# A change to a kernel

A Trainium2 kernel in raw Bass. Each change is traced through the code before it is run; then its result is given, and at the end why.

## The inputs

From the reference program:

~~~python
D_MODEL = 1024
BATCH = 1
SEQ = 512
DEPTH = 1
DEC_BATCH = 8
DEC_SEQ = 16
PAST_LEN = 512
CHUNK = 64
N_HEADS = 8
N_KV_HEADS = 2
HEAD_DIM = 64
GROUP = N_HEADS // N_KV_HEADS
ATT_WIDTH = N_HEADS * HEAD_DIM
KV_WIDTH = N_KV_HEADS * HEAD_DIM
N_IDX_HEADS = 8
IDX_DIM = 64
MAX_TOPK = 256
Q_BLOCK = 128
N_BUCKETS = 32
MAX_DISTANCE = 128
RW_HEADS = 8
RW_HEAD = 64
RW_WIDTH = RW_HEADS * RW_HEAD
DECAY_LORA = 64
AAA_LORA = 64
GATE_LORA = 128
GN_EPS = 64e-5
D_FF = 4 * D_MODEL
NORM_EPS = 1e-6
NEG = -1e30
RW_SPLITS = (RW_WIDTH, RW_WIDTH, RW_WIDTH, DECAY_LORA, AAA_LORA, GATE_LORA)
RW_COLS = sum(RW_SPLITS)
IN_SPLITS = (ATT_WIDTH, KV_WIDTH, KV_WIDTH, N_IDX_HEADS * IDX_DIM, IDX_DIM, N_IDX_HEADS,
             RW_COLS, D_MODEL, D_MODEL)
IN_COLS = sum(IN_SPLITS)
kernel_name = "dsa_rwkv7_gated_streaming_step"
_drawn_inputs = setup_inputs
def setup_inputs(seed: int = 0) -> dict:
    key = jax.random.key(seed)
    keys = iter(jax.random.split(key, 40))
    def nrm(shape, scale):
        return scale * jax.random.normal(next(keys), shape, jnp.float32)
    def unif(shape, lo, hi):
        return jax.random.uniform(next(keys), shape, jnp.float32, lo, hi)
    D = D_MODEL
    return {
        "x_prompt": nrm((BATCH, SEQ, D), 1.0),
        "x_sample": nrm((DEC_BATCH, DEC_SEQ, D), 1.0),
        "cache_k": nrm((DEPTH, DEC_BATCH, PAST_LEN, N_KV_HEADS, HEAD_DIM), 1.0),
        "cache_v": nrm((DEPTH, DEC_BATCH, PAST_LEN, N_KV_HEADS, HEAD_DIM), 1.0),
        "cache_kidx": nrm((DEPTH, DEC_BATCH, PAST_LEN, IDX_DIM), 1.0),
        "state_wkv": nrm((DEPTH, DEC_BATCH, RW_HEADS, RW_HEAD, RW_HEAD), 0.1),
        "state_shift": nrm((DEPTH, DEC_BATCH, 1, RW_COLS), 1.0),
        "rel_bias": nrm((N_BUCKETS, N_HEADS), 0.5),
        "norm1_g": 1.0 + nrm((DEPTH, D), 0.02),
        "w_in": nrm((DEPTH, D, IN_COLS), D ** -0.5),
        "w_att_out": nrm((DEPTH, ATT_WIDTH, D), ATT_WIDTH ** -0.5),
        "mu_shift": unif((DEPTH, RW_COLS), 0.0, 1.0),
        "w0": unif((DEPTH, RW_WIDTH), -6.0, 0.0),
        "w_decay_up": nrm((DEPTH, DECAY_LORA, RW_WIDTH), 0.1),
        "a0": nrm((DEPTH, RW_WIDTH), 0.1),
        "w_a_up": nrm((DEPTH, AAA_LORA, RW_WIDTH), AAA_LORA ** -0.5),
        "w_g_up": nrm((DEPTH, GATE_LORA, RW_WIDTH), GATE_LORA ** -0.5),
        "k_k": 0.85 + nrm((DEPTH, RW_WIDTH), 0.02),
        "k_a": 1.0 + nrm((DEPTH, RW_WIDTH), 0.02),
        "r_k": nrm((DEPTH, RW_HEADS, RW_HEAD), 0.1),
        "lnx_w": 1.0 + nrm((DEPTH, RW_WIDTH), 0.02),
        "lnx_b": nrm((DEPTH, RW_WIDTH), 0.01),
        "w_rw_out": nrm((DEPTH, RW_WIDTH, D), RW_WIDTH ** -0.5),
        "w_out": nrm((DEPTH, D, D), D ** -0.5),
        "norm2_g": 1.0 + nrm((DEPTH, D), 0.02),
        "w_ff1": nrm((DEPTH, D, D_FF), D ** -0.5),
        "w_ff2": nrm((DEPTH, D_FF, D), D_FF ** -0.5),
        "norm_f_g": 1.0 + nrm((D,), 0.02),
    }
def setup_inputs(seed=0):
    import zlib
    import numpy as np
    out = dict(_drawn_inputs(seed))
    spreads = {}
    factors = {'k_k': 8.388,
     'k_a': 2.899,
     'lnx_w': 8.0,
     'lnx_b': 46.39,
     'norm2_g': 3.243,
     'norm_f_g': 9.666,
     'rel_bias': 3.666}
    for name, (base, spread) in spreads.items():
        noise = np.random.default_rng([zlib.crc32(name.encode()), seed]).standard_normal(out[name].shape)
        drawn = base * np.exp(spread * noise) if base else spread * noise
        out[name] = __import__('jax').numpy.asarray(drawn.astype(out[name].dtype))
    for name, factor in factors.items():
        out[name] = (out[name] * factor).astype(out[name].dtype)
    return out
~~~

## The kernel

This version passes the check below. Parts that the changes do not touch are left out, as marked.

~~~python
from contextlib import ExitStack
import numpy as np
import concourse.bass as bass
from concourse import mybir
from concourse.alu_op_type import AluOpType as ALU
F32 = mybir.dt.float32
F32R = mybir.dt.float32r
BF16 = mybir.dt.bfloat16
ACT = mybir.ActivationFunctionType
D, SEQ, NB, DSEQ, PAST = 1024, 512, 8, 16, 512
TS = NB * DSEQ
T = SEQ + TS
# ... lines 13 to 18 stand in the diff
LK = PAST + DSEQ
DFF = 4 * D
TOPK_P, TOPK_S = min(256, SEQ // 4), min(256, LK // 4)
NEG = -1e30
TAKEN = -3e38
EPS, GN_EPS = 1e-6, 64e-5
# ... lines 25 to 50 left out
LINE = 768
MASK_AT = [0, 128, 384, 768, 1280]
# ... lines 53 to 77 left out
def constants():
    i, j = np.arange(P)[:, None], np.arange(P)[None, :]
    c = {}
    c["ident"] = (i == j) * 1.0
# ... lines 82 to 89 left out
CONST_1 = ("ident", "mean_d", "head_sum", "head_mean", "reset")
def e_constants():
    s, t = np.arange(P)[:, None] % HD, np.arange(HD)[None, :]
    out = []
    for block in (HD, DSEQ):
        same = s // block == t // block
# ... lines 96 to 102 left out
E_LT, E_PAIRT, E_MERGE, E_IDENT = 0, 4 * HD, 5 * HD, 10 * HD
# ... lines 104 to 111 left out
def phase(n):
    order = RW_AT[2:] + TILE_Q[1:]
    return divmod(order.index(n), 3) if n in order else (-1, 0)
TILE_AT = [NT - 1] + list(range(NT - 1))
def merges(i):
# ... lines 117 to 122 stand in the diff
    return x.rearrange("p (o c) -> p o c", o=1).to_broadcast([x.shape[0], n, x.shape[1]])
def bias_onehot():
    rel = np.arange(LINE) - LINE_0
    return np.array([[1.0 if bucket(int(r)) == b else 0.0 for r in rel] for b in range(32)])
def spread_masks():
# ... lines 128 to 132 left out
class Lane:
    def __init__(self, eng, own):
        self.eng, self.own, self.counts, self.last = eng, own, {}, None
    def __call__(self, ins, signal=None):
        sem = signal if signal is not None else self.own
        if isinstance(sem, tuple):
            ins.then_inc(sem[0], 1)
            self.last = sem
# ... lines 141 to 144 left out
        self.last = (sem, self.counts[key])
    def settle(self):
        if self.last is not None:
            self.eng.wait_ge(*self.last)
def build(nc, dram):
    base = (nc.sbuf_base + 63) // 64 * 64
    KI = 1024
    def at(name, kib, shape, dt=F32):
        return nc.alloc_sbuf_tensor_at(name, shape, dt, offset=base + int(kib * KI))
# ... lines 154 to 160 left out
    ar = at("ar", 56, [P, 4, NT, 2, P])
# ... lines 162 to 181 left out
    ident, mean_d, head_sum, head_mean = (const1[:, n * P:(n + 1) * P] for n in range(4))
# ... lines 183 to 192 left out
    wi = at("wi", C0 + 12.25, [P, NT, NH])
# ... lines 194 to 200 left out
    W0 = 153
# ... lines 202 to 212 left out
    e1 = at("e1", W0 + 36.75, [P, T])
    sq = at("sq", W0 + 39.25, [P, 2, T])
    rstd = at("rstd", W0 + 44.25, [P, T])
    sq_sum = at("sq_sum", W0 + 31.75, [P, T])
    onehot = at("onehot", W0 + 46.75, [32, LINE])
# ... lines 218 to 225 stand in the diff
    state = at("state", W0 + 30.25, [P, 4, HD])
    s_all = at("s_all", W0 + 31.25, [P, NB, 4, HD])
    from_state, u_eo = at("from_state", W0 + 49, [P, 4, 2, P]), at("u_eo", W0 + 49, [P, 2, NH, HD])
    v_eo = at("v_eo", C0 + 2, [P, 2, 4 * P])
    y_mean, y_tmp = at("y_mean", C0 + 12.25, [P, NT, NH]), at("y_tmp", C0 + 11.25, [P, NH])
    y_var, y_rs = at("y_var", C0 + 10.9375, [P, NT, NH]), at("y_rs", C0 + 11.09375, [P, NT, NH])
# ... lines 232 to 260 left out
    with ExitStack() as ctx:
        def sem(name):
            return ctx.enter_context(nc.semaphore(name))
        acc = ctx.enter_context(nc.psum_tensor("acc", [P, 2, 1024], F32))
        wk = ctx.enter_context(nc.psum_tensor("wk", [P, 4, 512], F32))
        tile_acc = [acc[:, n, A0:A0 + T] for n in range(2)]
        wk_lo = wk[:, 0:2, :].rearrange("p a b -> p (a b)")[:, A0:]
        wk_hi = wk[:, 2:4, :].rearrange("p a b -> p (a b)")[:, A0:]
# ... lines 269 to 295 left out
        inv_t_first, first_turned, inv_first = sem("inv_t_first"), sem("first_turned"), sem("inv_first")
        part_mm, part_set, update_mm, inv_set = sem("part_mm"), sem("part_set"), sem("update_mm"), sem("inv_set")
# ... lines 298 to 324 left out
        def store(eng, dst, src):
            eng.dma_start(dst, src).then_inc(out_done, 16)
            n_out[0] += 1
        block = ctx.enter_context(nc.Block())
        @block.sync
        def _(sp):
            sp.dma_start(const1[:, P:2 * P], dram["const1"][:, P:2 * P]).then_inc(mean_in, 16)
            for dst, name in ((rb, "rel_bias"), (onehot, "onehot")):
                sp.dma_start(dst[:], dram[name]).then_inc(table_in, 16)
            for i in range(4):
                sp.dma_start(xT[:, 2 * i:2 * i + 2, :], dram["xT"][:, 2 * i:2 * i + 2, :]).then_inc(x_in[i], 16)
            sp.dma_start(vec[:], dram["vec"]).then_inc(vec_in, 16)
            for u in range(RAW):
                sp.dma_start(w_raw[:, u, :], dram["w"][u]).then_inc(w_landed[u], 16)
            for dst, src in ((const1[:, 0:P], dram["const1"][:, 0:P]), (const1[:, 2 * P:], dram["const1"][:, 2 * P:]),
                             (shf[:], dram["shift_in"]), (lora[:], dram["lora"]), (gate_up[:], dram["gate_up"]),
                             (wi_mask[:], dram["wi_mask"])):
                sp.dma_start(dst, src).then_inc(const_in, 16)
            def load_units(lo, hi):
                while lo % RAW:
                    sp.wait_ge(w_split, lo - RAW + 1)
                    sp.dma_start(w_raw[:, lo % RAW, :], dram["w"][lo]).then_inc(w_landed[lo % RAW], 16)
                    lo += 1
                with sp.Fori(lo // RAW, hi // RAW) as i:
                    for r in range(RAW):
                        sp.wait_ge(w_split, i * RAW + (r - RAW + 1))
                        sp.dma_start(w_raw[:, r, :], dram["w"][bass.ds(i * RAW + r, 1)].rearrange("u p n -> (u p) n")
                                     ).then_inc(w_landed[r], 16)
                for u in range(hi // RAW * RAW, hi):
                    sp.wait_ge(w_split, u - RAW + 1)
                    sp.dma_start(w_raw[:, u % RAW, :], dram["w"][u]).then_inc(w_landed[u % RAW], 16)
            def load_at(u):
                sp.wait_ge(w_split, u - RAW + 1)
                sp.dma_start(w_raw[:, u % RAW, :], dram["w"][stream_at(u)]).then_inc(w_landed[u % RAW], 16)
            load_units(RAW, U_GATE + 4)
            sp.wait_ge(bonus_set, 4)
            sp.wait_ge(prep_set, 4)
            sp.dma_start(s_all[:].rearrange("p b j d -> p b (j d)"), dram["s_pairs"].rearrange("b p j d -> p b (j d)")
                         ).then_inc(s_landed, 16)
            for n in range(NB // 2):
                sp.wait_ge(s_new_set, n + 1)
# ... lines 366 to 372 stand in the diff
                    sp.wait_ge(fv_mm, NT)
                src = bass.AP(dram["line"].tensor, h * P * LINE + LINE_0 - (SEQ - P), [[LINE - 1, P], [1, SEQ]])
                sp.dma_start(bias_p[:, h, :], src).then_inc(bias_in[h % 4], 16)
            for h in range(NH):
                src = bass.AP(dram["line"].tensor, h * P * LINE + LINE_0 - PAST, [[LINE - 1, DSEQ], [1, LK]])
                sp.dma_start(bias_s[h * DSEQ:(h + 1) * DSEQ, :], src).then_inc(bias_in[4], 16)
            def load_k(b):
                if b >= 2:
                    sp.wait_ge(logit_mm, unit(S_FIRST + b - 2, 2) + 1)
                sp.dma_start(kc[b % 2][:], dram["k_cache"][b]).then_inc(kc_in[b % 2], 16)
            def load_v(b):
                if b >= 2:
                    sp.wait_ge(pv_mm, weighed(S_FIRST + b - 2, True))
                sp.dma_start(vc[b % 2][:], dram["v_cache"][b]).then_inc(vc_in[b % 2], 16)
            sp.wait_ge(s_stored, 16 * NB // 2)
            sp.wait_ge(state_set, 2 * (NT - 1) + 1)
            sp.dma_start(dram["wkv_prompt"], state[:]).then_inc(state_stored, 16)
            for u in range(U_GATE + 4, U_OUT):
                load_at(u)
                d = (u - U_GATE - 5) // 2
                if u == U_GATE + 8:
                    sp.wait_ge(y_mm, NT)
# ... lines 395 to 402 left out
        @block.gpsimd
        def _(pool):
# ... lines 405 to 440 left out
            for i in range(NT):
                pool.wait_ge(pair_set, 4 * i + 2)
                for level in range(merges(i)):
                    n = stage(i, level)
                    if n >= 2:
                        pool.wait_ge(part_mm, 2 * n - 2)
                    m = e_masks[:, E_MERGE + level * HD:E_MERGE + (level + 1) * HD]
                    nc.gpsimd.tensor_tensor(merge[n % 2][:], br[i % 2][:, :, 0, :], over_heads(m, NH), ALU.mult).then_inc(merge_set, 1)
                if i:
                    norm_y(i - 1)
            norm_y(NT - 1)
            def tiles_p(x):
                return x.rearrange("p (n t) -> p n t", n=NT)
# ... lines 454 to 468 left out
        @block.tensor
        def _(pe):
            mm, tr = nc.tensor.matmul, nc.tensor.transpose
            def gemm(u, out, first, last, x_hi, x_lo, k0, slot=None, each=None):
                pe.wait_ge(w_split, u + 1)
                s = u % SPLIT if slot is None else slot
                for b in range(4):
# ... lines 476 to 479 left out
                    for n, (w_, x_) in enumerate(((w_h, x_hi), (w_h, x_lo), (w_l, x_hi))):
                        go, end = first and b == 0 and n == 0, last and b == 3 and n == 2
                        mm(out[:, 0:CUT], w_, x_[:, k0 + b, 0:CUT], start=go, stop=end)
                        done = mm(out[:, CUT:T], w_, x_[:, k0 + b, CUT:T], start=go, stop=end)
                done.then_inc(w_used, 1)
            pe.wait_ge(table_in, 16 * N_TABLE)
            mm(wk_hi[0:NH, 0:CUT], rb[:], onehot[:, 0:CUT], start=True, stop=True)
            mm(wk_hi[0:NH, CUT:LINE], rb[:], onehot[:, CUT:LINE], start=True, stop=True).then_inc(line_mm, 1)
            pe.wait_ge(mean_in, 16)
            for src, sem_, count in ((sq_sum, sum_set, KD - 2), (sq[:, 1, :], sq_ready, KD)):
                pe.wait_ge(sem_, count)
                first = src is sq_sum
                mm(wk_lo[:, 0:CUT], mean_d, src[:, 0:CUT], start=first, stop=not first)
                done = mm(wk_lo[:, CUT:T], mean_d, src[:, CUT:T], start=first, stop=not first)
            done.then_inc(sq_used, 1)
            def score_units(lo, hi):
                for u in range(lo, hi):
# ... lines 497 to 502 left out
                    r = slice(HD * (h % 2), HD * (h % 2) + HD)
                    mm(wk[:, h % 2, 0:P * (q + 1)], qit[r, h // 2, q * P:(q + 1) * P], kit[r, 0:P * (q + 1)],
                       start=True, stop=True).then_inc(sc_mm, 1)
            def sample_steps(lo, hi):
                for b in range(lo, hi):
                    if b < NB:
# ... lines 509 to 514 left out
                        mm(wk_hi[:, 0:CUT], qis[:, b, :], kx[:, b, 0:CUT], start=True, stop=True)
                        mm(wk_hi[:, CUT:PAST], qis[:, b, :], kx[:, b, CUT:], start=True, stop=True)
                        mm(wk_hi[:, PAST:LK], qis[:, b, :], kit[0:HD, SEQ + b * DSEQ:SEQ + (b + 1) * DSEQ],
                           start=True, stop=True).then_inc(ss_mm, 1)
                    if b >= 1:
# ... lines 520 to 523 left out
                        mm(wk_lo[:, 0:CUT], wi_mat[:, c, :], relu_s[:, c % 2, 0:CUT], start=c == 0, stop=c == NB - 1)
                        mm(wk_lo[:, CUT:LK], wi_mat[:, c, :], relu_s[:, c % 2, CUT:LK],
                           start=c == 0, stop=c == NB - 1).then_inc(ss_sum, 1)
            def codes(j):
# ... lines 528 to 534 left out
                js = slice(j * P, (j + 1) * P)
                for cols in (slice(0, CUT), slice(CUT, T)):
                    for half, out in ((slice(0, HD), wk_lo), (slice(HD, P), wk_hi)):
                        done = mm(out[:, cols], lora[half, js], xlora[half, cols], start=True, stop=True)
                done.then_inc(codes_mm, 1)
            def key_squares(j):
                pe.wait_ge(ksq_set, j + 1)
                mm(wk_lo[:, 0:CUT], head_sum[:], e1[:, 0:CUT], start=True, stop=True)
                mm(wk_lo[:, CUT:T], head_sum[:], e1[:, CUT:T], start=True, stop=True).then_inc(ksq_mm, 1)
            def bonus_sums(j):
# ... lines 545 to 550 left out
                mm(wk_hi[:, 0:CUT], head_sum[:], r[:, 0:CUT], start=True, stop=True)
                mm(wk_hi[:, CUT:T], head_sum[:], r[:, CUT:T], start=True, stop=True).then_inc(rkb_mm, 1)
            for n in range(WIN_TILES):
# ... lines 554 to 563 left out
                if n == 1:
# ... lines 565 to 567 left out
                    for t in range(NT):
                        done = tr(wk[:, 0, t * NH:(t + 1) * NH], wit[HD:HD + NH, t * P:(t + 1) * P], ident[HD:HD + NH, HD:HD + NH])
# ... lines 570 to 572 left out
                    key_squares(j - 1)
                if step == 1 and 0 <= j <= 3:
                    codes(j)
            bonus_sums(3)
            def half(n):
                return slice(HD * n, HD * n + HD)
# ... lines 579 to 589 stand in the diff
                        pe.wait_ge(prep_set, 4)
                bank, src = (512, bt) if which == 0 else (0, kt)
                for j in range(4):
                    for n, (c, p) in enumerate(QUADRANTS):
                        done = mm(acc[half(c), p, bank + j * P:bank + (j + 1) * P],
                                  src[half(p), j, t * P + HD * c:t * P + HD * c + HD], ar[half(p), j, t, :, half(c)],
# ... lines 596 to 598 left out
            def pe_turn(i, n):
                t = TILE_AT[i]
                bank = wk[:, 2 + n // 2, :]
                for j in range(4):
                    done = tr(bank[:, j * P:(j + 1) * P], (vt, bt, kt)[n][:, j, t * P:(t + 1) * P], ident)
                done.then_inc(turn_mm, 1)
            def pe_first(i):
# ... lines 606 to 640 stand in the diff
                pe.wait_ge(pair_set, 4 * i + 4)
                if i:
                    pe.wait_ge(y_centred, i)
                    pe.wait_ge(g_set, g_sets(i))
                for a in range(2):
                    for j in range(4):
                        for c, p in QUADRANTS:
                            done = lone(wk[half(c), p, (4 * a + j) * HD:(4 * a + j + 1) * HD], kr[half(c), 4 * p + j, a, :],
                                        vt[half(c), j, t * P + HD * p:t * P + HD * p + HD], a == 0 and j == 0)
                done.then_inc(fv_mm, 1)
            def pe_from_state(i, c, a):
# ... lines 652 to 654 left out
                for j in range(4):
                    for p in range(2):
                        done = lone(wk[half(c), p, (4 * a + j) * HD:(4 * a + j + 1) * HD], ar[half(p), j, t, a, half(c)],
                                    state[half(p), j, :], False)
                if a == 0:
                    done.then_inc(g_mm, 1)
            def pe_u(i, c):
                pe.wait_ge(g_set, g_sets(i) + (c + 1 if i else 1))
# ... lines 663 to 669 stand in the diff
                t = TILE_AT[i]
                lone(wk[:, 3, 0:4 * HD], ident, state[:].rearrange("p j d -> p (j d)"), True)
                for j in range(4):
                    for p in range(2):
                        at_ = t * P + HD * p
                        lone(wk[half(p), 3, j * HD:(j + 1) * HD], kt[half(c), j, at_:at_ + HD], vt[half(c), j, at_:at_ + HD], False)
            def pe_u_to_state(i, c):
                t = TILE_AT[i]
                pe.wait_ge(u_set, g_sets(i) + c + 1)
                for j in range(4):
                    for p in range(2):
                        at_ = t * P + HD * p
                        done = lone(wk[half(p), 3, j * HD:(j + 1) * HD], bt[half(c), j, at_:at_ + HD], u_sb[half(c), 4 * p + j, :],
                                    False)
                done.then_inc(state_mm, 1)
            def pe_outputs(i):
# ... lines 686 to 688 left out
                for j in range(4):
                    for c, p in QUADRANTS:
                        done = lone(wk[half(c), p, (4 + j) * HD:(5 + j) * HD], br[i % 2][half(c), 4 * p + j, 1, :],
                                    u_sb[half(c), 4 * p + j, :], False)
                done.then_inc(y_mm, 1)
            def pe_y_turn(i, out):
                pe.wait_ge(y_normed, i + 1)
                for j in range(4):
                    done = tr(out[:, j * P:(j + 1) * P], ar[:, j, TILE_AT[i], 1, :], ident)
                done.then_inc(yt_mm, 1)
            def pe_samples_state(n):
                pe.wait_ge(s_landed, 16)
                for b in range(4 * n, 4 * n + 4):
                    for j in range(4):
                        for p in range(2):
                            out = wk[half(p), 2 + n, j * P:(j + 1) * P].rearrange("p (a t) -> p a t", a=2)[
                                :, :, b % 4 * DSEQ:(b % 4 + 1) * DSEQ]
                            done = lone(out, s_all[half(p), b, j, :], ar[half(p), j, NT - 1, :, b * DSEQ:(b + 1) * DSEQ],
                                        b % 4 == 0 and j == 0)
                done.then_inc(start_mm, 1)
            def pe_samples_new(n):
                out, rows = wk[:, 3 - n % 2, :], slice(2 * DSEQ * n, 2 * DSEQ * (n + 1))
# ... lines 711 to 716 left out
                for j in range(4):
                    for p in range(2):
                        at_ = SEQ + HD * p
                        mm(out[half(p), j * P:(j + 1) * P], bt[rows, j, at_:at_ + HD], u_eo[rows, :, 4 * p + j, :], start=True, stop=False)
                        done = mm(out[half(p), j * P:(j + 1) * P], kt[rows, j, at_:at_ + HD],
# ... lines 722 to 728 left out
            for level in range(merges(0)):
                for p in range(2):
                    pe_part(0, level, p)
                if level == 0:
                    pe.wait_ge(turn_set, 1)
                    pe_turn(0, 1)
                if level == 1:
                    pe_turn(0, 2)
                if level == 2:
                    pe.wait_ge(turn_set, 2)
                    pe_samples_state(0)
                    pe.wait_ge(turn_set, 3)
# ... lines 741 to 746 stand in the diff
            pe.wait_ge(start_set, 2)
            for a in range(2):
                for j in range(4):
                    for p in range(2):
                        done = lone(wk[:, p, (4 * a + j) * HD:(4 * a + j + 1) * HD], from_state[:, j, a, :], ident[:, half(p)], False)
# ... lines 752 to 760 left out
                pe_part(1, 0, p)
            pe_outputs(0)
            pe_update(1, 0, 0)
            pe.wait_ge(turn_set, 4)
            pe_turn(1, 1)
            pe_update(1, 0, 1)
# ... lines 767 to 772 stand in the diff
                    pe.wait_ge(s_new_set, 3)
                    pe_turn(1, 2)
                pe_update(1, level, 0)
                if level == 1:
                    pe_samples_new(1)
                pe_update(1, level, 1)
            for i in range(1, NT - 1):
# ... lines 780 to 809 left out
                pe_update(following, 1, 0)
                pe.wait_ge(state_set, 2 * i + 1)
                pe_turn(following, 2)
                pe_update(following, 1, 1)
                pe.wait_ge(turn_set, 3 * following + 2)
                pe_y_turn(i - 1, wk[:, 2, :])
# ... lines 816 to 826 stand in the diff
            for n in range(4):
                done = tr(acc[:, 0, n * P:(n + 1) * P], vT[:, n * P:(n + 1) * P], ident)
            done.then_inc(v_mm, 1)
            pe.wait_ge(turn_set, 3 * i + 3)
            pe.wait_ge(yt_set, i - 1)
# ... lines 832 to 837 left out
            pe_y_turn(i - 1, acc[:, 1, 0:512])
# ... lines 839 to 843 left out
            def gate_stat(j):
                src = sgd[:].rearrange("p (n t) -> p n t", n=NT)
                m = gate_up[:, j * P:(j + 1) * P]
                mm(wk_lo[:, 0:CUT], m, src[:, 0:CUT // P, :], start=True, stop=True)
                mm(wk_lo[:, CUT:T], m, src[:, CUT // P:, :], start=True, stop=True).then_inc(gn_gate, 1)
            def logits(d):
# ... lines 850 to 858 left out
                out = [acc[:, 0, g * 512:g * 512 + w] for g in range(2)]
                for g in range(2):
                    mm(out[g], qT[half(g), j, q * P:(q + 1) * P], kT[half(g), 0:w], start=True, stop=False)
                for g in range(2):
                    mm(out[g], ident_b[:], amask[:, MASK_AT[q]:MASK_AT[q] + w], start=False, stop=True).then_inc(logit_mm, 1)
            def turn(d):
                for g in range(2):
# ... lines 866 to 868 left out
                    for k in range(d // 4 + 1):
                        done = tr(wk[:, g, k * P:(k + 1) * P], prob[:, (2 * d + g) % 4, k * P:(k + 1) * P], ident)
                    done.then_inc(turned, 1)
            def weigh(d):
                q, j = divmod(d, 4)
                pe.wait_ge(turned_set, turn_unit(d, 1) + 1)
                if j == 0 and q == 1:
                    pe.wait_ge(yt_set, NT)
# ... lines 877 to 880 left out
                out = wk[:, 2 + q % 2, :]
                for k in range(q + 1):
                    for g in range(2):
                        done = mm(out[half(g), j * P:(j + 1) * P], v_prompt[:, k, half(g)], prob_t[:, g, k * P:(k + 1) * P],
                                  start=k == 0, stop=k == q)
                done.then_inc(pv_mm, 1)
            def sample_logits(d):
                b = d - S_FIRST
                out = acc[:, 0, :]
# ... lines 890 to 893 left out
                m, at_ = rep[:, b * P:(b + 1) * P], MASK_AT[4]
                mm(out[:, 0:PAST], qs[:, b, :], kc[b % 2][:], start=True, stop=False)
                mm(out[:, 0:PAST], m, amask[:, at_:at_ + PAST], start=False, stop=True)
                mm(out[:, PAST:LK], qs[:, b, :], kT[:, SEQ + b * DSEQ:SEQ + (b + 1) * DSEQ], start=True, stop=False)
                mm(out[:, PAST:LK], m, amask[:, at_ + PAST:at_ + LK], start=False, stop=True).then_inc(logit_mm, 1)
            def sample_turn(d):
                pe.wait_ge(prob_set, unit(d, 2) + 1)
                pe.wait_ge(turned_set, turn_unit(d, 2))
                for k in range(4):
                    tr(wk[:, 0, k * P:(k + 1) * P], prob_s[:, k * P:(k + 1) * P], ident)
                tr(wk[0:DSEQ, 1, 0:P], prob_s[:, PAST:LK], ident).then_inc(turned, 1)
            def sample_weigh(d):
# ... lines 906 to 910 left out
                out = wk[:, 3 - d // 4 % 2, :]
                for k in range(4):
                    mm(out[:, 0:P], vc[b % 2][:, k, :], prob_t_s[:, k * P:(k + 1) * P], start=k == 0, stop=False)
                mm(out[:, 0:P], v_new[:, b, :], prob_t_s[0:DSEQ, 4 * P:5 * P], start=False, stop=True).then_inc(pv_mm, 1)
            for d in range(STEPS):
# ... lines 916 to 921 left out
                else:
                    pe.wait_ge(yt_set, NT - 1)
                gemm(U_GATE + 2 * d, tile_acc[1], True, False, h_hi, h_lo, 0)
                if d == 1:
                    pe_y_turn(NT - 1, wk[:, 3, :])
# ... lines 927 to 951 left out
            def x1_stat(norm):
                for src, sem_, count in ((x_sum, sum_set, (KD - 2) * (norm + 1)), (x_sq, sq_ready, KD * (norm + 1))):
                    pe.wait_ge(sem_, count)
                    first = src is x_sum
                    mm(wk_lo[:, 0:CUT], mean_d, src[:, 0:CUT], start=first, stop=not first)
                    done = mm(wk_lo[:, CUT:T], mean_d, src[:, CUT:T], start=first, stop=not first)
# ... lines 958 to 1004 left out
        @block.scalar
        def _(act):
# ... lines 1007 to 1021 left out
            def scores_relu(lo, hi):
                for u in range(lo, hi):
# ... lines 1024 to 1027 left out
                    do(A(relu_p[:, u % 2, 0:P * (q + 1)], wk[:, h % 2, 0:P * (q + 1)], ACT.Relu), sc_relu)
# ... lines 1029 to 1034 left out
            def store_line(piece):
                rows = slice(piece * P // len(LINE_AT), (piece + 1) * P // len(LINE_AT))
# ... lines 1037 to 1039 left out
            for n in range(WIN_TILES):
# ... lines 1041 to 1055 left out
                elif n <= 4:
                    j = n - 1
                    do(A(qit[:, j, :], a[:, 0:SEQ], ACT.Copy, scale=HD ** -0.5))
                    for half in range(2):
                        src = a[HD * half:HD * half + HD, SEQ:T].rearrange("p (b t) -> p b t", b=NB)
                        dst = qis[:].rearrange("p b (h t) -> p b h t", h=NH)[:, :, 2 * j + half, :]
                        do(A(dst, src, ACT.Copy, scale=HD ** -0.5), freed(n) if half else None)
                    if n == 2:
                        act.wait_ge(wi_turned, 1)
                        do(A(wi[:].rearrange("p t h -> p (t h)"), wk[:, 0, 0:NT * NH], ACT.Copy), wi_set)
# ... lines 1066 to 1071 left out
                elif n in RW_AT:
# ... lines 1073 to 1079 left out
                    dst = {12: xlora[:], 13: sgd[:]}.get(c)
                    if dst is None:
                        dst = (rx[:, j % 2, :], kxs[:, j % 2, :], vt[:, j, :])[kind]
# ... lines 1083 to 1085 left out
                    do(A(dst, a, ACT.Copy, scale=omm[:, c:c + 1]), shifted)
                else:
# ... lines 1088 to 1091 left out
                    else:
# ... lines 1093 to 1095 left out
                        for g in range(2):
                            rows = slice(HD * g, HD * g + HD)
                            src = a[rows, SEQ:T].rearrange("p (b t) -> p b t", b=NB)
                            dst = qs[rows, :, :].rearrange("p b (h t) -> p b h t", h=NH)[:, :, 4 * g + j, :]
                            do(A(dst, src, ACT.Copy, scale=-HD ** -0.5), freed(n) if g else None)
# ... lines 1101 to 1112 left out
                if n == MASKS_AT:
                    act.wait_ge(line_out, 16 * len(LINE_AT))
                    act.dma_start(e_masks[:], dram["e_masks"]).then_inc(masks_in, 16)
# ... lines 1116 to 1153 left out
            def columns(x):
                return x.rearrange("p j c -> p (j c)")
            def act_turned(i, n):
                t = TILE_AT[i]
                act.wait_ge(turn_mm, 3 * i + n + 1)
                do(A((vt, bt, kt)[n][:, :, t * P:(t + 1) * P], wk[:, 2 + n // 2, :].rearrange("p (j c) -> p j c", j=4), ACT.Copy), turn_set)
# ... lines 1160 to 1170 stand in the diff
            def act_u(i, rows):
                act.wait_ge(u_mm, g_sets(i) + rows.start // HD + 1)
                do(A(columns(u_sb[rows]), wk[rows, 2, :], ACT.Copy), u_set)
            def act_y_square(i):
                t = TILE_AT[i]
# ... lines 1176 to 1181 left out
            def act_y_turned(i, src):
                act.wait_ge(yt_mm, i + 1)
                do(A(ar[:, :, TILE_AT[i], 0, :], src.rearrange("p (j c) -> p j c", j=4), ACT.Copy), yt_set)
            def half_a(g):
                return slice(HD * g, HD * g + HD)
            lower, upper, every = slice(0, HD), slice(HD, P), slice(0, P)
# ... lines 1188 to 1194 left out
            for n in range(2):
                act.wait_ge(start_mm, n + 1)
                do(A(from_state[:].rearrange("p j a c -> p (j a) c")[:, :, HD * n:HD * n + HD],
                     wk[:, 2 + n, :].rearrange("p (g c) -> p g c", g=8), ACT.Copy), start_set)
            for e in range(2):
                do(A(v_eo[:, e, :].rearrange("p (j c) -> p j c", j=4), vt[:, :, SEQ:T], ACT.Copy,
                     scale=e_masks[:, E_PARITY + e:E_PARITY + e + 1]), v_eo_set)
# ... lines 1202 to 1207 left out
            for e in range(2):
                do(A(columns(u_eo[:, e]), columns(u_sb[:]), ACT.Copy, scale=e_masks[:, E_PARITY + e:E_PARITY + e + 1]), u_eo_set)
            for level in range(1, merges(1)):
                act_part(1, level)
                if level == 1:
                    act_y_square(0)
                if level == 3:
                    act_y_root(0)
            act_turned(1, 2)
            for i in range(1, NT - 1):
# ... lines 1218 to 1228 left out
                act_y_turned(i - 1, wk[:, 2, :])
# ... lines 1230 to 1234 left out
            i = NT - 1
            do(A(ident_b[:], ident, ACT.Copy), rep_set)
# ... lines 1237 to 1240 left out
            do(A(v_new[:].rearrange("p b c -> p (b c)"), acc[0:DSEQ, 1, :], ACT.Copy), v_set)
            do(A(v_prompt[:].rearrange("p b c -> p (b c)"), acc[:, 0, 0:512], ACT.Copy), v_set)
            act_g(i, upper)
            act_y_turned(i - 1, acc[:, 1, 0:512])
            act_u(i, upper)
            act.wait_ge(y_mm, NT)
            def tiles_a(x):
                return x.rearrange("p (n t) -> p n t", n=NT)
# ... lines 1249 to 1266 left out
            def turned_out(d):
# ... lines 1268 to 1270 left out
                for g in range(2):
                    act.wait_ge(turned, turn_unit(d, g) + 1)
                    do(A(prob_t[:, g, 0:w], wk[:, g, 0:w], ACT.Copy), turned_set)
            def sample_turned_out(d):
# ... lines 1275 to 1279 left out
                do(A(prob_t_s[0:DSEQ, 4 * P:5 * P], wk[0:DSEQ, 1, 0:P], ACT.Copy))
                do(A(prob_t_s[:, 0:PAST], wk[:, 0, 0:PAST], ACT.Copy), turned_set)
            def att_of(q):
                act.wait_ge(pv_mm, weighed(4 * q + 3))
                do(A(ar[:, :, q, 1, :], wk[:, 2 + q % 2, :].rearrange("p (j t) -> p j t", j=4), ACT.Copy), att_out)
            def sample_of(d):
                b = d - S_FIRST
                act.wait_ge(pv_mm, weighed(d, True))
                for g in range(2):
                    src = wk[half_a(g), 3 - d // 4 % 2, 4 * g * DSEQ:4 * (g + 1) * DSEQ].rearrange("p (j t) -> p j t", j=4)
                    do(A(ar[half_a(g), :, NT - 1, 1, b * DSEQ:(b + 1) * DSEQ], src, ACT.Copy), sample_out)
# ... lines 1291 to 1297 left out
            act_y_square(NT - 1)
            act.wait_ge(state_stored, 16)
            for d in range(STEPS):
# ... lines 1301 to 1308 left out
                if d == 0:
                    act_y_root(NT - 1)
                if d == 1:
                    act_y_turned(NT - 1, wk[:, 3, :])
                if d in NORM_AT:
# ... lines 1314 to 1317 left out
                    else:
                        act.wait_ge(v_stored, 16)
                        act.wait_ge(yt_set, NT)
# ... lines 1321 to 1389 left out
        @block.vector
        def _(dve):
# ... lines 1392 to 1446 left out
            def topk_rounds(first, count):
                for q, r, k in rounds[first:first + count]:
# ... lines 1449 to 1461 left out
            def shift(n):
                c = RW_ORDER[RW_AT.index(n)]
                kind, j = c // 4, c % 4
                dst = {12: xlora[:], 13: sgd[:]}.get(c)
                if dst is None:
                    dst = (rx[:, j % 2, :], kxs[:, j % 2, :], vt[:, j, :])[kind]
                a, m = tile_acc[n % 2], v("mu", c)
                d_s = dst[:, SEQ:T].rearrange("p (b t) -> p b t", b=NB)
# ... lines 1470 to 1473 left out
                do(V.scalar_tensor_tensor(dst[:, 1:SEQ], a[:, 0:SEQ - 1], m, dst[:, 1:SEQ], ALU.mult, ALU.add), freed(n))
            def tiles(x):
                return x.rearrange("p (n t) -> p n t", n=NT)
            def half_d(g):
                return slice(HD * g, HD * g + HD)
# ... lines 1479 to 1533 left out
                return x[:, t, :].rearrange("q (j p) -> q j p", j=4)
            def dve_pairs(i, n, p):
                mask = e_masks[:, E_LT + P * (i == 0):E_LT + P * (i == 0) + P]
                dst, bank = (kr, 0) if n else (br[i % 2], 512)
                dve.wait_ge(pair_mm[p], 2 * i + n + 1)
                do(V.tensor_tensor(dst[:, 4 * p:4 * p + 4].rearrange("p j a c -> p j (a c)"),
# ... lines 1540 to 1556 stand in the diff
                dve.wait_ge(state_mm, n + 1)
                do(V.tensor_tensor(state[:], wk[:, 3, 0:4 * HD].rearrange("p (j d) -> p j d", j=4),
                                   pc[:, :, n:n + 1].to_broadcast([P, 4, HD]), ALU.mult), state_set)
            def dve_y_centre(i):
                t = TILE_AT[i]
                y, mean = wk[:, 0:2, 256:512].rearrange("q p (j d) -> q j p d", j=4), head_stat(y_mean, t)
# ... lines 1563 to 1584 left out
            def dve_sample_states(n):
                new = s_all[:, 2 * n:2 * n + 2]
                dve.wait_ge(s_new_mm, n + 1)
                do(V.tensor_tensor(new, wk[:, 3 - n % 2, :].rearrange("p (j e d) -> p e j d", j=4, e=2), new, ALU.add))
                do.settle()
                decay = pc[:, :, 8 + 2 * n:10 + 2 * n].rearrange("p j (e o) -> p e j o", o=1).to_broadcast([P, 2, 4, HD])
                do(V.tensor_tensor(new, new, decay, ALU.mult), s_new_set)
            dve.wait_ge(masks_in, 16)
            do.settle()
            do(V.memset(state[:], 0.0), state_set)
            for p in range(2):
                dve_pairs(0, 0, p)
# ... lines 1597 to 1603 stand in the diff
                dve_pairs(1, 0, p)
                dve_first(1, p)
            dve.wait_ge(fv_mm, 1)
            for p in range(2):
                dve_pairs(1, 1, p)
# ... lines 1609 to 1625 left out
            for i in range(1, NT - 1):
# ... lines 1627 to 1649 left out
            i = NT - 1
# ... lines 1651 to 1653 left out
            def reduced(d, i, src, bias, w):
# ... lines 1655 to 1660 left out
                do(V.tensor_tensor_reduce(logit[:, i % 2, 0:w], src, bias, 1.0, 3e38, ALU.add, ALU.min, least[:, n:n + 1]), logit_set)
# ... lines 1662 to 1668 left out
            for d in range(STEPS):
                q, j = divmod(d, 4)
                w = MASK_W[q]
                for g in range(2):
# ... lines 1673 to 1675 left out
                    reduced(d, g, acc[:, 0, g * 512:g * 512 + w], bias_p[:, h, SEQ - P - q * P:SEQ - P - q * P + w], w)
                if d == 0:
                    dve_y_var(NT - 1)
                early = TOPK_IN_STEP[d] // 2
                topk_rounds(done_rounds, early)
                if d == 0:
                    dve_y_root(NT - 1)
                for g in range(2):
                    normalized(d, g, prob[:, (2 * d + g) % 4, 0:w])
                if d >= S_FIRST:
                    if d == S_FIRST:
                        dve.wait_ge(bias_in[4], 16 * NH)
                    reduced(d, 2, acc[:, 0, 0:LK], bias_s[:], LK)
# ... lines 1689 to 1769 left out
def lay_out(i):
# ... lines 1771 to 1778 left out
    at = np.cumsum([0, 512, 128, 128, 512, 64, 8, 1792, D, D])
# ... lines 1780 to 1787 left out
    for c in range(KD):
        cs = slice(c * P, (c + 1) * P)
        stream += [units(ga[:, cs]), units(gb[:, cs]), units(w_att[:, cs]), units(w_rw[:, cs])]
    stream += [units(i["w_out"][0][:, c * P:(c + 1) * P]) for c in range(KD)]
    for half in range(2):
# ... lines 1793 to 1806 left out
    one = {
# ... lines 1808 to 1819 left out
        "e_masks": e_constants().astype(f),
# ... lines 1821 to 1826 left out
def hand_back(r):
    y = np.asarray(r["y"]).transpose(2, 1, 0).reshape(T, D)
    k, vv, ki = (np.asarray(r[n]).T for n in ("new_k", "new_v", "new_kidx"))
    last = np.asarray(r["last_row"]).transpose(2, 1, 0).reshape(NB + 1, 14 * P)
# ... lines 1831 to 1833 left out
    return tuple(np.ascontiguousarray(a) for a in (
        y[:SEQ].reshape(1, SEQ, D), y[SEQ:].reshape(NB, DSEQ, D),
        k[:SEQ].reshape(kv), vv[:SEQ].reshape(kv), ki[:SEQ].reshape(1, 1, SEQ, HD), wp, last[0].reshape(1, 1, 1, -1),
        k[SEQ:].reshape(kvs), vv[SEQ:].reshape(kvs), ki[SEQ:].reshape(1, NB, DSEQ, HD), ws, last[1:].reshape(1, NB, 1, -1)))
def kernel(**inputs):
# ... lines 1839 to 1842 left out
    dram = {n: nc.dram_tensor(n, a.shape, F32, kind="ExternalInput").ap() for n, a in arrays.items()}
    dram |= {n: nc.dram_tensor(n, s, F32, kind="ExternalOutput").ap() for n, s in OUTS.items()}
    dram["line"] = nc.dram_tensor("line_scratch", (NH, P, LINE), F32, kind="Internal").ap()
    dram["wi_by_head"] = nc.dram_tensor("wi_scratch", (NH, TS), F32, kind="Internal").ap()
    build(nc, dram)
    return hand_back(run_bass_kernel_spmd(nc, [arrays], core_ids=[0]).results[0])
~~~

## The check

Each version is built for the chip and then run in the instruction-level simulator with its race detector on. The run must end, and the outputs must be finite and agree with the reference within bounds. A version can fail by a data race, a semaphore race, a deadlock, NaN or inf, wrong values, a read of memory that it has not written, or a refusal by the build. The simulator fills memory that was never written with NaN and refuses most reads of bytes that still belong to an earlier tile.

## Change 1, to the kernel above

~~~diff
--- before.py
+++ after.py
@@ -13,6 +13,7 @@
 P = 128
 KD = D // P
 HD = 64
+HB = 32
 NH = 8
 RW_TILES = 14
 NT = T // P
@@ -117,6 +118,10 @@
     return 5 if i else 3
 def stage(i, level):
     return (5 * i - 2 if i else 0) + level
+def added(i, level):
+    return stage(i, level) + (1 if i else 0)
+def inverted(i):
+    return 2 * added(i, 5 if i else 4)
 def g_sets(i):
     return 2 * i - 1 if i else 0
 def over_heads(x, n):
@@ -218,8 +223,9 @@
     line = at("line", W0 + 49.75, [NH, LINE])
     e_masks = at("e_masks", W0 + 46, [P, E_COLS])
     br = [at(f"br{q}", W0 + (18.25, 0)[q], [P, NH, 2, HD]) for q in range(2)]
-    invs = [at(f"invs{q}", W0 + (22.25, 4)[q], [P, 2, 2, 4, HD]) for q in range(2)]
-    part = at("part", W0 + 8, [P, NH, HD])
+    invs = [at(f"invs{q}", W0 + (22.25, 4)[q], [P, 2, 2, 4, HB]) for q in range(2)]
+    solve = [at(f"solve{q}", W0 + (24.25, 6)[q], [P, 2, 4, HD]) for q in range(2)]
+    part = at("part", W0 + 8, [P, NH, HB])
     merge = [at(f"merge{n}", W0 + 10 + 2 * n, [P, NH, HD]) for n in range(2)]
     kr = at("kr", W0 + 14, [P, NH, 2, HD])
     g_sb, u_sb = at("g_sb", W0 + 26.25, [P, NH, HD]), at("u_sb", W0 + 28.25, [P, NH, HD])
@@ -366,7 +372,7 @@
                 sp.dma_start(dram["wkv_sample"][2 * n:2 * n + 2].rearrange("b p j d -> p b (j d)"),
                              s_all[:, 2 * n:2 * n + 2].rearrange("p b j d -> p b (j d)")).then_inc(s_stored, 16)
             sp.wait_ge(line_out, 16 * len(LINE_AT))
-            sp.wait_ge(inv_set, 2 * stage(NT - 1, merges(NT - 1)))
+            sp.wait_ge(inv_set, inverted(NT - 1))
             sp.wait_ge(y_mm, NT - 1)
             for h in (0, 4, 1, 5, 2, 6, 3, 7):
                 if h == NH - 1:
@@ -579,11 +585,13 @@
             def lone(out, lhsT, rhs, start):
                 return mm(out, lhsT, rhs, start=start, stop=True, skip_group_check=True)
             QUADRANTS = ((0, 0), (1, 1), (0, 1), (1, 0))
+            def block(b):
+                return slice(HB * b, HB * b + HB)
             def pe_pairs(i, which):
                 t = TILE_AT[i]
                 if which == 0:
                     if i:
-                        pe.wait_ge(inv_set, 2 * stage(i - 1, merges(i - 1)))
+                        pe.wait_ge(inv_set, inverted(i - 1))
                     else:
                         pe.wait_ge(*freed(WIN_TILES - 2))
                         pe.wait_ge(*freed(WIN_TILES - 1))
@@ -606,35 +614,53 @@
                 for p in range(2):
                     pe.wait_ge(inv_t_first, 2 * i + p + 1)
                     for j in range(4):
-                        for c in range(2):
-                            done = mm(acc[half(c), p, 512 + j * HD:512 + (j + 1) * HD], invs[i % 2][half(c), p, 1, j, :],
-                                      ident[half(c), half(c)], start=True, stop=True)
+                        for b in range(4):
+                            mm(acc[block(b), p, 512 + j * HB:512 + (j + 1) * HB], solve[i % 2][block(b), p, j, block(b % 2)],
+                               ident[block(b), block(b)], start=True, stop=True)
+                    for b in range(4):
+                        done = mm(acc[block(b), p, 640:768].rearrange("q (j d) -> q j d", j=4), ident[block(b), block(b)],
+                                  solve[i % 2][block(b), p, :, block(b % 2)], start=True, stop=True)
                     done.then_inc(first_turned, 1)
             def pe_part(i, level, p):
                 n = stage(i, level)
                 if level:
-                    pe.wait_ge(inv_set, 2 * (n - 1) + p + 1)
+                    pe.wait_ge(inv_set, 2 * added(i, level - 1) + p + 1)
                 else:
                     pe.wait_ge(inv_first, 2 * i + p + 1)
                     pe.wait_ge(pair_set, 4 * i + 3 + p)
                 pe.wait_ge(merge_set, n + 1)
                 for j in range(4):
-                    for c in range(2):
-                        done = mm(acc[half(c), p, j * HD:(j + 1) * HD], merge[n % 2][half(c), 4 * p + j, :],
-                                  invs[i % 2][half(c), p, 0, j, :], start=True, stop=True)
+                    for b in (range(4) if level < 4 else (0, 2)):
+                        to, cols = (b, b % 2) if level < 4 else (b + 1, 1)
+                        done = mm(acc[block(to), p, j * HB:(j + 1) * HB], merge[n % 2][block(b), 4 * p + j, block(cols)],
+                                  invs[i % 2][block(b), p, 0, j, :], start=True, stop=True)
                 done.then_inc(part_mm, 1)
             def pe_update(i, level, p):
-                n, last = stage(i, level), level == merges(i) - 1
-                pe.wait_ge(part_set, 2 * n + p + 1)
+                pe.wait_ge(part_set, 2 * stage(i, level) + p + 1)
                 inv, inv_t = invs[i % 2][:, p, 0], invs[i % 2][:, p, 1]
-                for j in range(4):
-                    for c in range(2):
-                        if not last:
-                            mm(acc[half(c), p, 512 + j * HD:512 + (j + 1) * HD], inv_t[half(c), j, :], part[half(c), 4 * p + j, :],
-                               start=True, stop=True)
-                        done = mm(acc[half(c), p, 768 + j * HD:768 + (j + 1) * HD], part[half(c), 4 * p + j, :],
-                                  inv_t[half(c), j, :], start=True, stop=True)
+                if level == 4:
+                    for j in range(4):
+                        for b in (1, 3):
+                            at_ = 512 + j * HD + HB
+                            done = mm(acc[block(b - 1), p, at_:at_ + HB], part[block(b), 4 * p + j, :], inv_t[block(b), j, :],
+                                      start=True, stop=True)
+                else:
+                    for j in range(4):
+                        for b in range(4):
+                            if i or level < 2:
+                                mm(acc[block(b), p, 512 + j * HB:512 + (j + 1) * HB], inv_t[block(b), j, :],
+                                   part[block(b), 4 * p + j, :], start=True, stop=True)
+                            done = mm(acc[block(b), p, 640 + j * HB:640 + (j + 1) * HB], part[block(b), 4 * p + j, :],
+                                      inv_t[block(b), j, :], start=True, stop=True)
                 done.then_inc(update_mm, 1)
+            def pe_diagonal(i, p):
+                if not i:
+                    pe.wait_ge(inv_set, 2 * added(0, 2) + p + 1)
+                for b in range(4):
+                    out = acc[block(b), p, 512:768].rearrange("q (j d) -> q j d", j=4)[:, :, block(b % 2)]
+                    done = mm(out, ident[block(b), block(b)], invs[i % 2][block(b), p, 1, :, :], start=True, stop=True)
+                if not i:
+                    done.then_inc(update_mm, 1)
             def pe_from_v(i):
                 t = TILE_AT[i]
                 pe.wait_ge(turn_set, 3 * i + 1)
@@ -663,7 +689,7 @@
                 for p in range(2):
                     for j in range(4):
                         n = 4 * p + j
-                        done = mm(wk[half(c), 2, n * HD:(n + 1) * HD], invs[i % 2][half(c), p, 1, j, :], g_sb[half(c), n, :],
+                        done = mm(wk[half(c), 2, n * HD:(n + 1) * HD], solve[i % 2][half(c), p, j, :], g_sb[half(c), n, :],
                                   start=True, stop=True)
                 return done
             def pe_to_state(i, c):
@@ -741,6 +767,8 @@
                     pe_samples_state(1)
                 for p in range(2):
                     pe_update(0, level, p)
+            for p in range(2):
+                pe_diagonal(0, p)
             pe_from_v(0)
             pe_pairs(1, 0)
             pe.wait_ge(fv_mm, 1)
@@ -767,6 +795,9 @@
             for level in range(1, merges(1)):
                 for p in range(2):
                     pe_part(1, level, p)
+                if level == 4:
+                    for p in range(2):
+                        pe_diagonal(1, p)
                 if level < 4:
                     pe_samples_new((0, 0, 2, 3)[level])
                 else:
@@ -816,11 +847,14 @@
                 for level in range(2, merges(following)):
                     for p in range(2):
                         pe_part(following, level, p)
+                    if level == 4:
+                        for p in range(2):
+                            pe_diagonal(following, p)
                     for p in range(2):
                         pe_update(following, level, p)
             i = NT - 1
             pe_from_v(i)
-            pe.wait_ge(inv_set, 2 * stage(i, merges(i)))
+            pe.wait_ge(inv_set, inverted(i))
             pe_from_state(i, 0, 0)
             for b in range(NB):
                 tr(acc[0:DSEQ, 1, b * P:(b + 1) * P], vT[:, SEQ + b * DSEQ:SEQ + (b + 1) * DSEQ], ident)
@@ -1160,11 +1194,11 @@
             def act_first(i):
                 for p in range(2):
                     act.wait_ge(first_turned, 2 * i + p + 1)
-                    do(A(columns(invs[i % 2][:, p, 0]), acc[:, p, 512:768], ACT.Copy), inv_first)
+                    do(A(invs[i % 2][:, p].rearrange("q n j d -> q (n j d)"), acc[:, p, 512:768], ACT.Copy), inv_first)
             def act_part(i, level):
                 for p in range(2):
                     act.wait_ge(part_mm, 2 * stage(i, level) + p + 1)
-                    do(A(columns(part[:, 4 * p:4 * p + 4, :]), acc[:, p, 0:256], ACT.Copy), part_set)
+                    do(A(columns(part[:, 4 * p:4 * p + 4, :]), acc[:, p, 0:4 * HB], ACT.Copy), part_set)
             def act_g(i, rows):
                 act.wait_ge(g_mm, g_sets(i) + rows.start // HD + 1)
                 do(A(g_sb[rows].rearrange("q (p j) d -> q p (j d)", p=2), wk[rows, 0:2, 0:256], ACT.Copy), g_set)
@@ -1540,17 +1574,22 @@
                                    acc[:, p, bank:bank + 512].rearrange("p (j c) -> p j c", j=4), over_heads(mask, 4), ALU.mult),
                    pair_set)
             def dve_first(i, p):
-                first = invs[i % 2][:, p, 1]
+                first = solve[i % 2][:, p]
                 do(V.tensor_tensor(first, acc[:, p, 512:1024].rearrange("q (j a d) -> q j a d", j=4, a=2)[:, :, 0, :],
                                    over_heads(e_masks[:, E_PAIRT:E_PAIRT + HD], 4), ALU.mult))
                 do.settle()
                 do(V.tensor_tensor(first, first, over_heads(e_masks[:, E_IDENT:E_IDENT + HD], 4), ALU.add), inv_t_first)
             def dve_inverse(i, level, p):
-                dve.wait_ge(update_mm, 2 * stage(i, level) + p + 1)
-                if level == merges(i) - 1:
-                    dst, src = invs[i % 2][:, p, 1].rearrange("q j d -> q (j d)"), acc[:, p, 768:1024]
+                dve.wait_ge(update_mm, 2 * added(i, level) + p + 1)
+                if level == (4 if i else 3):
+                    mask = e_masks[:, E_LT + P * (i == 0) + HD:E_LT + P * (i == 0) + P]
+                    do(V.tensor_tensor(solve[i % 2][:, p], acc[:, p, 512:768].rearrange("q (j d) -> q j d", j=4), over_heads(mask, 4),
+                                       ALU.mult), inv_set)
+                    return
+                if level == 2 and not i:
+                    dst, src = invs[i % 2][:, p, 1].rearrange("q j d -> q (j d)"), acc[:, p, 640:768]
                 else:
-                    dst, src = invs[i % 2][:, p].rearrange("q n j d -> q (n j d)"), acc[:, p, 512:1024]
+                    dst, src = invs[i % 2][:, p].rearrange("q n j d -> q (n j d)"), acc[:, p, 512:768]
                 do(V.tensor_tensor(dst, dst, src, ALU.add), inv_set)
             def dve_state(i, c):
                 n = 2 * TILE_AT[i] + c
@@ -1597,7 +1636,7 @@
                 dve_first(0, p)
             for p in range(2):
                 dve_pairs(0, 1, p)
-            for level in range(merges(0)):
+            for level in range(merges(0) + 1):
                 for p in range(2):
                     dve_inverse(0, level, p)
             for p in range(2):
~~~

### Trace

1. The hunks, in order.
- `HB = 32` is added, with the helpers `added` and `inverted`.
- SBUF: `invs` shrinks to last dim `HB`, `solve[q]` is new at W0+24.25 and W0+6 KiB, and `part` shrinks to `HB`.
- SP: the `inv_set` wait becomes `inverted(NT - 1)`.
- PE: the helper `block(b)` is added; `pe_pairs` waits on `inverted(i - 1)`.
- `pe_first`, `pe_part` and `pe_update` work on 32-partition blocks in `acc[:, p]`, columns 0:128 and 512:768.
- `pe_diagonal` is new and writes `acc[:, p, 512:768]`; `pe_u` reads `solve`.
- `pe_diagonal` is called for tile 0, tile 1 and `following`; the last `inv_set` wait becomes `inverted(i)`.
- ACT: `act_first` fills both halves of `invs`; `act_part` copies 128 columns.
- DVE: `dve_first` writes `solve`; `dve_inverse` gains a final mask step; the tile 0 loop gains a trip.

2. The name `block`. `def block(b)` is local to the `@block.tensor` function, which is defined inside `build`. The decorators `@block.scalar` and `@block.vector` resolve in the scope of `build` and are untouched.

3. SBUF. `invs[q]` is 2·2·4·32·4 = 2048 B, covering 22.25–24.25 and 4–6 KiB. `solve[q]` is 2·4·64·4 = 2048 B, covering 24.25–26.25 and 6–8 KiB. `g_sb` starts at 26.25 and `part` at 8, so both tensors lie inside the old 4 KiB of `invs`.

4. Counts. `merges` is 3 for tile 0 and 5 otherwise; `stage(i, 0)` is 0, 3, 8, 13, 18 for NT = 5.
- Tile 0 increments `update_mm` six times in updates and twice in `pe_diagonal`, giving 8. `dve_inverse(0, 3, p)` waits for 7 and 8.
- `inv_set` after tile 0 is 8, and `inverted(0)` = 2·added(0, 4) = 8.
- Tile 1: added(1, 0) = 4, so waits run from 9 to 18, and `inverted(1)` = 2·9 = 18.
- Tile 4: added(4, 0) = 19, waits run from 39 to 48, and `inverted(4)` = 48 = 8 + 4·10.
- `pe_part(1, 1, 0)` waits for `inv_set` 9, the increment of `dve_inverse(1, 0, 0)`.
- `part_mm`, `part_set` and `merge_set` keep `stage`, and the pool's `part_mm` wait of `2 * n - 2` is unchanged. The counts agree. The DVE loops for tiles 1 to 4 are left out.

5. Operand positions. Blocks start at partitions 0, 32, 64 and 96. In every new matmul `lhsT` and `rhs` share one block. The Trainium skill, "TensorE: Matmul & The Clock Gate", allows tile rows and columns at 0/32/64/96, taken from the operand and output start partitions. That page also says `xdata[3]` quadrant 3 has a hardware bug in the `xbus_sel` table, a field it places on LDW/MM for trn1; it reports a 4×4 packing measured at K=M=32. The PSUM outputs are fp32, at most 128 columns, inside one bank.

6. PSUM banks. `acc[:, p, 0:512]` is bank 2p and `acc[:, p, 512:1024]` is bank 2p+1. The Trainium skill, "PSUM — Partial Sum Buffer", measures a collision for two TensorE writes from different row tiles into one bank × quadrant. Is there such a pair?
- `pe_first`: row tile b writes quadrant b only.
- `pe_part`, level 4: row 0 writes quadrant 1 and row 2 writes quadrant 3. Earlier levels wrote quadrant 1 from row 1, but the `inv_set` wait follows their completion.
- `pe_update`, level below 4: row b writes quadrant b.
- Level 4, tile i ≥ 1: `pe_diagonal` writes bank 2p+1, quadrant b, from row tile b. `pe_update(i, 4, p)` then writes `acc[block(b - 1), p, at_:at_ + HB]` from row tile b, so row 1 writes quadrant 0 and row 3 writes quadrant 2 of the same bank. These are different row tiles in one bank × quadrant, which step 7 follows.

7. Order between `pe_diagonal(i, p)` and `pe_update(i, 4, p)`. For i ≥ 1 `pe_diagonal` carries no increment, since `if not i: done.then_inc(update_mm, 1)`. The only wait of `pe_update` is `pe.wait_ge(part_set, 2 * stage(i, level) + p + 1)`. That count follows `act_part(i, 4)`, which follows `part_mm` of `pe_part(i, 4, p)`, issued before the diagonal.
- In the `following` loop the PE order is part p0, part p1, diagonal p0, diagonal p1, update p0, update p1.
- `part_set` for p = 0 can arrive while part p1 and the diagonals still run. No semaphore therefore says that the diagonal is complete.
- The TensorE page states that matmuls start and end in program order, but also that matmuls on different row groups run concurrently. The PSUM page leaves synchronisation between row tiles to software.
- For p = 0, the four matmuls of diagonal p1 lie between, one on each row tile; for p = 1, the eight matmuls of update p0 lie between, on rows 1 and 3 only. These are spacing, not a wait on completion.
- The two writes cover disjoint columns (block 0 against block 1 of each 64-column group), yet collision goes by bank × quadrant. The pair is unsynchronised by any printed semaphore.

8. Is the diagonal ordered after the DVE read of bank 2p+1? `pe_part(1, 4, p)` waits for `inv_set` 2·7+p+1 = 15, 16, the adds of level 3. Both precede `pe_diagonal(1, p)` on the queue, which also makes `invs[..., 1]` final. Tile 0 waits for 5 and 6 itself. Closed.

9. Are bytes read that were never written?
- `act_part` at level 4 reads quadrants 0 and 2 of columns 0:128, which level 3 wrote; only blocks 1 and 3 are used.
- The final mask step reads all of 512:768. Lower off-diagonal blocks hold finite leftovers of levels 0–3, which wrote those columns on every quadrant. For tile 0 all off-diagonal blocks are leftovers.
- The mask must zero these and keep the diagonal. Its slice is the second half of the `E_LT` pair used for `br[..., 1, :]`; the lines that build it are left out.
- `dve_first` writes `solve` before `pe_first` reads it, under `inv_t_first`. `act_first` writes all of `invs[:, p]` before `pe_part` reads it, under `inv_first`.

10. Values. `pe_first` puts each transposed diagonal block at 512:640 and an identity copy at 640:768, matching n = 0 and n = 1. At level 4 `part` = Mᵀ·inv₀ lands on partitions b+1, and the update `part`ᵀ·inv_t₁ lands at rows b−1, columns 32:64, the upper block of the transposed inverse. All matmuls have `start=True`, which clears bits and not data, so neighbouring columns survive. For tile 0, `i or level < 2` skips 512:640 at level 2, and the DVE branch reads only 640:768.

11. Reuse of `solve`. `dve_first(i + 2)` overwrites what `pe_u(i)` reads, at the same point where the old `invs[:, p, 1]` was overwritten; the deciding waits are left out. The final write of `solve` follows `update_mm`, which follows `pe_first`. `act_first` now writes `invs` n = 1; its last readers, the matmuls of tile i−2, precede `first_turned`.

12. Weighing. Counts, space, first writes and algebra close as far as the lines are printed. The one open place is step 7: row tile 0 and row tile 1 write quadrant 0 of bank 2p+1 with no completion wait between them, first at tile 1, level 4, where sample work lies between, and closest in the `following` loop. Intervening matmuls make an actual overlap on the chip unlikely, but they are no semaphore, and for p = 1 none sits on row tile 0. A PSUM bank conflict between row tiles is the forecast, with a pass as the next most likely result.

Verdict before the run: it fails with a data race (chance of passing: 42 in 100).

### Result

The version failed with a data race.

~~~text
PsumBankConflict: PSUM bank conflict (core 0): PE WRITE(acc) and the earlier PE WRITE(acc) both use PSUM bank 1, partitions 0-31, and nothing orders them: the earlier instruction is PE instruction #2344 and engine PE is only synchronized with PE instructions through #2335. PSUM collision: two Tensor Engine matmuls from different row tiles (stationary operands at SBUF partitions 0 and 32, tiling mode 32x32) write the same PSUM bank quadrant (partitions 0-31 and 0-31) without ordering. The PE array runs different row tiles of one tiling mode concurrently; on trn2 this is NRT error 1004 (PSUM_COLLISION) at 4 or more fp32 columns per matmul and silently wrong sums at 1-2 columns.
Prior Instruction I-3445 :  PE Matmult out=[dt.float32@acc_set+512:[[2048, 32], [64, 4], [1, 32]]] in=[dt.float32@invs1_114_set+128:[[512, 32], [1, 128]], dt.float32@const1_75_set:[[1152, 32], [1, 32]]] start_tensor_calc=True stop_tensor_calc=True tile_size=(32, 32) tile_position=(0, 0) 
Current Instruction I-3459 :  PE Matmult wait:S[part_set]>=15 out=[dt.float32@acc_set+544:[[2048, 32], [1, 32]]] in=[dt.float32@invs1_114_set+16512:[[512, 32], [1, 32]], dt.float32@part_117_set+8192:[[256, 32], [1, 32]]] start_tensor_calc=True stop_tensor_calc=True tile_size=(32, 32) tile_position=(32, 0) 
~~~

## Trying a fix

Step 7 found it: I-3445 is `pe_diagonal(1, 0)`, block 0; I-3459 is `pe_update(1, 4, 0)`, row tile 32, waiting for `part_set` 15. Issuing each diagonal before its `pe_part` puts it under that wait, in both loops; it then needs its own `inv_set` wait.

~~~diff
--- before.py
+++ after.py
@@ -655,6 +655,5 @@
                 done.then_inc(update_mm, 1)
             def pe_diagonal(i, p):
-                if not i:
-                    pe.wait_ge(inv_set, 2 * added(0, 2) + p + 1)
+                pe.wait_ge(inv_set, 2 * added(i, 3 if i else 2) + p + 1)
                 for b in range(4):
                     out = acc[block(b), p, 512:768].rearrange("q (j d) -> q j d", j=4)[:, :, block(b % 2)]
@@ -795,8 +794,7 @@
             for level in range(1, merges(1)):
                 for p in range(2):
+                    if level == 4:
+                        pe_diagonal(1, p)
                     pe_part(1, level, p)
-                if level == 4:
-                    for p in range(2):
-                        pe_diagonal(1, p)
                 if level < 4:
                     pe_samples_new((0, 0, 2, 3)[level])
@@ -847,8 +845,7 @@
                 for level in range(2, merges(following)):
                     for p in range(2):
+                        if level == 4:
+                            pe_diagonal(following, p)
                         pe_part(following, level, p)
-                    if level == 4:
-                        for p in range(2):
-                            pe_diagonal(following, p)
                     for p in range(2):
                         pe_update(following, level, p)
~~~

`part_mm` now completes after the diagonal of the same p, so `part_set` 15 and 16 cover both diagonals of tile 1, and later tiles follow the same chain. The new wait, `2 * added(i, 3) + p + 1`, is the count `pe_part` already waits for, so it adds no deadlock and keeps the DVE read of the bank ahead. No count or space changes. What remains is a second fault in the left-out loops or the mask values; a pass is likely. Chance of passing: 88 in 100.

The patched version passed the check.

The pass confirms that each `part_set` wait now covers the diagonal of its own p, in both loops; the patched version was not run on a chip. This cures the fault: the order is real, and the 32-wide blocks stay. Given up is only the diagonal's place behind both `pe_part` calls. An increment on the diagonal, on a semaphore of its own so that the `update_mm` counts stay, with a wait in `pe_update` would also order the pair; that form was not run.

## Why change 1 failed

The Trainium skill, "PSUM — Partial Sum Buffer", gives the rule: two TensorE writes from different row tiles of one tiling mode into one bank × quadrant need synchronisation by software, whatever the columns. Such an overlap at 32 columns raises error 1004 on a chip; whether these two writes overlap there was not run. Before the change the inverse updates wrote `half(c)` from row tile `half(c)`, so among those writes no two row tiles met in a quadrant.

The trace in hindsight. The forecast was right. Steps 6 and 7 decided it: they found the two row tiles in one quadrant and a `part_set` wait that covers only matmuls issued before the diagonal. Step 12 placed it first at tile 1, level 4, where the message reports it. One clause of step 12 does not hold: no sample work lies between that pair, since `pe_samples_new` runs there only under `level < 4`. What lies between is the rest of the diagonals, a wait on `s_new_set` and `pe_turn(1, 2)`, which turns a prompt tile. Its transposes use all 128 rows of the array, so the clause of step 12 that for p = 1 no matmul in between sits on row tile 0 holds only in the `following` loop, and at tile 1 step 7 leaves these transposes out of what lies between. The forecast did not rest on either clause. The result settles the doubt of steps 7 and 12: matmuls in between are no ordering for the check. The repair alters only order and a wait, so the simulator pass of the patched version supports the mask in step 9 and the reuse of `solve` in step 11, both of which rested on left-out lines.

To carry over. When a change makes matmuls from different row tiles of one tiling mode write one PSUM bank × quadrant, check that the later matmul's wait derives from the completion increment of that earlier matmul or of one issued after it, or that an explicit drain lies between them. Disjoint columns and matmuls in between do not order them for the check.
